# A change to a kernel

A Trainium2 kernel in raw Bass. Each change is traced through the code before it is run; then its result is given, and at the end why.

## The inputs

From the reference program:

~~~python
D_MODEL = 1024
BATCH = 1
SEQ = 256
DEPTH = 1
GRID_W = 64
CTX_LEN = 256
HEAD_DIM = 64
GLA_WIDTH = D_MODEL // 4
RWKV_WIDTH = D_MODEL // 4
SSD_WIDTH = D_MODEL - GLA_WIDTH - RWKV_WIDTH
GLA_HEADS = GLA_WIDTH // HEAD_DIM
GLA_DV = HEAD_DIM
GLA_DK = HEAD_DIM // 2
GLA_KEY_WIDTH = GLA_HEADS * GLA_DK
GLA_GATE_RANK = 16
GLA_GATE_TAU = 16.0
GLA_CHUNK = 16
RWKV_HEADS = RWKV_WIDTH // HEAD_DIM
RWKV_N = HEAD_DIM
RWKV_DECAY_RANK = 32
RWKV_A_RANK = 32
RWKV_GATE_RANK = 64
RWKV_DECAY_SCALE = 0.606531
RWKV_LN_EPS = 64e-5
SSD_HEADS = SSD_WIDTH // HEAD_DIM
SSD_P = HEAD_DIM
SSD_N = 128
SSD_GROUPS = 2
SSD_CONV = 4
SSD_CHUNK = 64
N_EXPERTS = 32
TOP_K = 4
D_FF = D_MODEL
SWIGLU_LIMIT = 7.0
SWIGLU_ALPHA = 1.702
NORM_EPS = 1e-6
GLA_COLS = 2 * GLA_KEY_WIDTH + 2 * GLA_WIDTH + 2 * GLA_GATE_RANK
RWKV_COLS = 3 * RWKV_WIDTH + 2 * RWKV_DECAY_RANK + RWKV_A_RANK + RWKV_GATE_RANK
SSD_XBC = SSD_WIDTH + 2 * SSD_GROUPS * SSD_N
IN_COLS = GLA_COLS + RWKV_COLS + SSD_COLS
~~~

The reference program's inputs, by name, type and shape:

~~~text
x: float32 [1, 256, 1024]
c: float32 [1, 1024]
ctx: float32 [1, 256, 1024]
c_ctx: float32 [1024]
w_ada: float32 [1, 1024, 6144]
b_ada: float32 [1, 6144]
norm1_g: float32 [1, 1024]
norm2_g: float32 [1, 1024]
w_in: float32 [1, 1024, 3280]
gla_gate_w: float32 [1, 2, 16, 128]
gla_gate_b: float32 [1, 2, 128]
gla_norm_g: float32 [1, 4, 64]
rw_mu: float32 [1, 2, 928]
rw_w0: float32 [1, 2, 256]
rw_w2: float32 [1, 2, 32, 256]
rw_a0: float32 [1, 256]
rw_a2: float32 [1, 32, 256]
rw_g2: float32 [1, 64, 256]
rw_kk: float32 [1, 256]
rw_ka: float32 [1, 256]
rw_rk: float32 [1, 4, 64]
rw_lnx_g: float32 [1, 4, 64]
rw_lnx_b: float32 [1, 4, 64]
ssd_conv_w: float32 [1, 4, 1024]
ssd_conv_b: float32 [1, 1024]
ssd_dt_bias: float32 [1, 2, 8]
ssd_a_log: float32 [1, 2, 8]
ssd_d: float32 [1, 8]
ssd_norm_g: float32 [1, 512]
w_out: float32 [1, 1024, 1024]
router_w: float32 [1, 1024, 32]
router_b: float32 [1, 32]
moe_w_gu: float32 [1, 32, 1024, 2048]
moe_b_gu: float32 [1, 32, 2048]
moe_w_down: float32 [1, 32, 1024, 1024]
moe_b_down: float32 [1, 32, 1024]
final_norm_g: float32 [1024]
~~~

## The kernel

This version passes the check below. Parts that the changes do not touch are left out, as marked.

~~~python
from contextlib import ExitStack
import concourse.bass as bass
import numpy as np
from concourse import mybir
from concourse.alu_op_type import AluOpType as ALU
F32 = mybir.dt.float32
I32 = mybir.dt.int32
ACT = mybir.ActivationFunctionType
P = 128
D, L, NT = 1024, 256, 512
KD = D // P
GRID_W = 64
DECAY = 0.606531
E, TOPK, FF, SLOTS = 32, 4, 1024, 64
LOWEST = -3.0e38
EXTRA = L * TOPK // SLOTS
WORDS = 53152
RING = 8
# ... lines 19 to 33 left out
def constants():
    u, t = np.arange(P)[:, None], np.arange(P)[None, :]
    same = u // 64 == t // 64
# ... lines 37 to 46 left out
    last[:, 65] = (np.arange(P) // E + 1) * SLOTS
# ... lines 48 to 58 left out
        self.full, self.free, self.at = full, free, {}
# ... lines 60 to 68 left out
        g, _, before, _ = self.at[name]
# ... lines 70 to 79 left out
        g, _, before, _ = self.at[name]
        eng.wait_ge(self.free[g], before + parts)
    def emptied(self, eng, name):
        g, _, _, after = self.at[name]
# ... lines 84 to 108 left out
    at = {}
# ... lines 110 to 121 left out
DOUBLINGS = 6
# ... lines 123 to 141 left out
def rwkv_round_table():
    t = []
    def both(name, bank, parts=1):
# ... lines 145 to 147 left out
    def prepare(s, part):
        if part == 0:
            both(f"cu{s}", upper)
        if part == 1:
            both(f"ab{s}", lower)
        if part == 2:
            both(f"ak{s}", lower)
        if part == 3:
            both(f"bk{s}", lower)
            both(f"at{s}", upper)
        if part == 4:
            both(f"bv{s}", lower)
    def conclude(s, part):
        if part == 0:
            both(f"qg{s}", lower)
        if part == 1:
            both(f"mt{s}", lower)
        if part == 2:
            both(f"nv{s}", lower)
        if part == 3 and s > 0:
            both(f"rs{2 * s}", lower)
        if part == 4 and s < 3:
            both(f"rs{2 * s + 1}", lower)
        if part == 5 and s >= 2:
            both(f"ol{s}", lower)
    for part in range(4):
        prepare(0, part)
    for s in range(4):
# ... lines 176 to 180 left out
        if s:
            for part in range(5):
                conclude(s - 1, part)
# ... lines 184 to 189 left out
    for part in (0, 1, 2, 3, 5):
        conclude(3, part)
    t.append(("ro", 0, 1))
    return t
def hybrid_block(nc, a):
    with ExitStack() as ctx:
        sem = lambda name: ctx.enter_context(nc.semaphore(name))
        arena = ctx.enter_context(nc.sbuf_tensor("arena", [P, WORDS], F32))
        ints = ctx.enter_context(nc.sbuf_tensor("ints", [P, 2 * EXTRA + 8], I32))
        PS = ctx.enter_context(nc.psum_tensor("PS", [P, 8, 512], F32))
# ... lines 200 to 291 left out
        PLAIN, TURNED, SERIES = 0, 1, 2
# ... lines 293 to 311 left out
        over = lambda first, n: Area(first.offset, first.offset + n)
# ... lines 313 to 328 left out
        hg = mb_.take(2, KD, 2 * SLOTS)
        h2k, bgrow = ma.take(2, D), ma.take(FF)
        bdn, m5r, fgr = bgrow, hg[:, 1].rearrange("p k t -> p (k t)"), held[1][:, 0:D]
        this_e = ma.take(SLOTS)
# ... lines 333 to 339 left out
        after = lambda first, n: Area(first.offset, first.offset + n)
        masks = Area(C_TXB * P, C_IOTA * P)
        m5h, glu, lin, sgm = (masks.take(512) for _ in range(4))
        biases = after(w0b, 768)
        act_, selw = biases.take(512), biases.take(2, 2, SLOTS)
        factors = after(W2A, 1024)
        ye, actT = factors.take(512), factors.take(4, 2, SLOTS)
        rows = after(csil, 768)
        SW, sel = rows.take(2, L), rows.take(2, 2 * SLOTS)
        gT = after(rtw, 256).take(L)
        small_masks = after(C[:, C_SMALL, :], 256)
        rt1, rt2 = small_masks.take(2, E), small_masks.take(2, E)
        left = small_masks.take(2, E + 4)
        BD = slice(64, 64 + E)
        rtwA = lin[:, 0:KD * E].rearrange("p (k e) -> p k e", k=KD)
        r2 = small[:, 46:48]
        partial = glu[:, 0:L]
        msk3 = act_[:, 0:192].rearrange("p (a b) -> p a b", a=2)
        by_half = small[:, 53:57]
        ring_start = first_blocks + [slots[0], slots[2], slots[4]] + [xT.rearrange("p k t -> p (k t)"), after_cat]
        ring = [arena[:, ap.offset:ap.offset + 4096] for ap in ring_start] + held
        result = ring[0][:, 0:2 * D].rearrange("p (a b) -> p a b", a=2)
        full = [sem(f"pair_full{g}") for g in range(5)]
        free = [sem(f"pair_free{g}") for g in range(5)]
        R = Rounds(round_table(), full, free)
        bank_full = [sem(f"bank_full{g}") for g in range(8)]
        bank_free = [sem(f"bank_free{g}") for g in range(8)]
        Q = Rounds(rwkv_round_table(), bank_full, bank_free)
        named = lambda names: [sem(n) for n in names.split()]
        ident_in = sem("ident_in")
        consts_in, params_in, x_in, mats_in, xT_in = named("consts_in params_in x_in mats_in xT_in")
        late_in, hg_part = sem("late_in"), sem("hg_part")
        zeroed = sem("zeroed")
        slot_full = {s: sem(f"slot_full{s}") for s in (0, 1, 2, 3, 4, 5, 12, 13)}
        ring_full = [sem(f"ring_full{r}") for r in range(RING + 2)]
        ring_free = [sem(f"ring_free{r}") for r in range(RING + 2)]
        slot_free = {s: sem(f"slot_free{s}") for s in (0, 1, 2, 3, 4, 5, 12, 13)}
        vec_step, act_step, moe_vec = named("vec_step act_step moe_vec")
        pool_step, kk_norm, shift_init = named("pool_step kk_norm shift_init")
        silu_c, squares1, var1, root_ready, diag_ready, mod_ready = named("silu_c squares1 var1 root_ready diag_ready mod_ready")
        conv_init, conv_silu = named("conv_init conv_silu")
        h_by_vec, h_by_act = named("h_by_vec h_by_act")
        dt_abs, dt_exp, dt_ready, ctx_w, xw_ready = named("dt_abs dt_exp dt_ready ctx_w xw_ready")
        E_ready, w_ready, ssq_ready, sn_std = named("E_ready w_ready ssq_ready sn_std")
        gz_abs, gz_exp, g_ready, gkw_ready, qi_exp, qi_ready = named("gz_abs gz_exp g_ready gkw_ready qi_exp qi_ready")
        lv_arg, lv_exp, lk_ready, level_half, gsq_ready, gn_std, gla_done = named("lv_arg lv_exp lk_ready level_half gsq_ready gn_std gla_done")
        rw_tanh, rz_sig, lw_ready, kk_sq, rw_pre, gate_sig = named(
            "rw_tanh rz_sig lw_ready kk_sq rw_pre gate_sig")
        rw_in, squares_ready, cat_ready, ssd_done = named("rw_in squares_ready cat_ready ssd_done")
        block_parts, out_parts = named("block_parts out_parts")
        first_out, half_by_token, sums_ready = named("first_out half_by_token sums_ready")
        hats_ready, diag_set, series_set = named("hats_ready diag_set series_set")
        rows_ready, = named("rows_ready")
        rt_max, rt_exp, mask_ready, gates_ready, onehot_ready = named("rt_max rt_exp mask_ready gates_ready onehot_ready")
        sel_ready, selw_ready, gathered, hg_ready, glu_ready, sig_ready, act_ready = named(
# ... lines 395 to 401 stand in the diff
                return PS[:, 7, 0:min(n, 512)]
            return PS[:, 2 * g:2 * g + 2, :].rearrange("p a b -> p (a b)")[:, 0:n]
        def bank_of(name):
            return PS[:, 2 * R.group(name) + 1, :]
        def o_of(h):
            return h % 2 * 2 + h // 2
        def bank(name, n=512):
            return PS[:, Q.group(name), 0:n]
        def kept(j):
            return slice(PLAIN, SERIES + 1) if j < DOUBLINGS - 2 else slice(PLAIN, SERIES + 1, 2) if j == DOUBLINGS - 2 else slice(SERIES, SERIES + 1)
        def doubled(name, u, j):
            return PS[:, Q.group(name) + u, 0:384].rearrange("p (m x t) -> p m x t", m=2, x=3)[:, :, kept(j), :]
        def banks(name, n):
            b = Q.group(name)
            return PS[:, b:b + 2, 0:n].rearrange("p b (c y) -> p b c y", c=2)
        def small_mask(i, *shape):
            m = C[:, C_SMALL:C_SMALL + 3, :].rearrange("p a b -> p (a b)")[:, 64 * i:64 * i + 64]
            for _ in shape:
                m = m.unsqueeze(1)
            return m.to_broadcast([P, *shape, 64])
        def tile_of(s, d):
            return TILE_ORDER[d][s]
        def tile_cols(s, d):
            return slice(tile_of(s, d) * P, tile_of(s, d) * P + P)
        def lat_cols(s, d):
            return slice((tile_of(s, d) - 2) * P, (tile_of(s, d) - 1) * P)
        def state(d, i):
            return Nv[d][:, d, :, :] if i == 1 else Sh[d][:, i - 2, :, :]
        def chunk_of(i, d):
            return i % 2 if d == 0 else 1 - i % 2
        def Cb(i, n=1):
            return C[:, i:i + n, :].rearrange("p a b -> p (a b)")
        loads = [(s, 2, "ada", 2 * m) for m, s in enumerate((0, 2, 4, 12))]
        def streamed(kind, n):
            return (2 * ((n + 1) % 2), 2, "in", n) if kind == "in" else (4 + n % 2, 1, "ada", n)
        used, n_ada = [], 8
        for g, names in enumerate(W_GROUPS):
            for name in names:
                for j in range(len(PROJ[name])):
                    if name == names[-1] and j == len(PROJ[name]) - 1:
                        used.append(("in", g))
                    for _ in range(ADA_LOAD_AFTER.get((name, j), 0)):
                        used.append(("ada", n_ada))
                        n_ada += 1
        loads += [streamed(kind, n) for kind, n in (("in", 0), ("ada", 8), ("in", 1), ("ada", 9))]
        loads += [streamed(kind, n + 2) for kind, n in used if n + 2 < (len(W_GROUPS) if kind == "in" else 24)]
        loads += [(2 + n, 1, "out", n) for n in range(4)]
        base = [0] * 14
        holder = [None] * 14
        place, before = {}, {}
        for s, width, kind, n in loads:
            before[kind, n] = sorted({h for h in holder[s:s + width] if h})
            base[s] += 1
# ... lines 455 to 467 left out
        def ring_at(m, i, s, past=False):
            q = PER * i + s
            r, used = q % RING, q // RING
            here = isinstance(m, int) and m == AHEAD
            if here and q in (4, 5):
                return RING + q - 4, 0
            if r in (4, 5) and (here or past):
                used -= 1
            return r, m * 3 + used
# ... lines 477 to 480 left out
        def _(sp):
# ... lines 482 to 484 left out
            def load_ada(n):
                s = place["ada", n][0]
                slot_wait("ada", n)
                if n < 8:
                    first = arena[:, slots[s].offset:slots[s].offset + 4096]
                    sp.dma_start(first, a["ada_first"][n // 2].rearrange("p k c -> p (k c)")).then_inc(slot_full[s], 16)
# ... lines 491 to 509 left out
            def load_slot(r, e, s):
                src = gu_k[bass.ds(e, 1), s, :, :] if s < 4 else dn_k[bass.ds(e, 1), s - 4, :, :]
                sp.dma_start(ring[r], src.rearrange("a p c -> p (a c)")).then_inc(ring_full[r], 16)
            def load_part(r, e, s, x):
                at = slice(512 * x, 512 * x + 512)
                src = gu_k[bass.ds(e, 1), s, :, :].rearrange("a p c -> p (a c)")[:, at]
                sp.dma_start(ring[r][:, at], src).then_inc(ring_full[r] if x == 7 else block_parts, 16)
# ... lines 517 to 544 left out
            for x in range(2):
                sp.dma_start(bgrow[32 * x:32 * x + E, :], a["moe_b_gu"][0, :, FF * x:FF * x + FF]).then_inc(late_in, 16)
# ... lines 547 to 555 left out
            for q in range(RING, PER * GROUP):
                r, used = q % RING, q // RING
                sp.wait_ge(ring_free[r], used)
                load_slot(r, q // PER, q % PER)
            def load_group(m, past=False):
                for i in range(GROUP):
                    for s in range(PER):
                        r, used = ring_at(m, i, s, past)
                        if r < RING:
                            sp.wait_ge(ring_free[r], used)
# ... lines 566 to 573 left out
            with sp.If(extra > 0):
                with sp.Fori(0, extra) as j:
                    e = sp.value_load(ints[0:1, bass.ds(j + 8, 1)], min_val=0, max_val=E - 1)
                    for s in range(PER):
                        r, used = extra_at(j, s)
                        sp.wait_ge(ring_free[r], used)
                        load_slot(r, e, s)
            for i in range(2):
                sp.wait_ge(out_ready, i + 1)
                sp.dma_start(a["out"][0, i * P:(i + 1) * P, :], result[:, i, :]).then_inc(out_done, 16)
            sp.wait_ge(out_done, 32)
# ... lines 585 to 644 left out
        def _(act):
# ... lines 646 to 873 left out
            for half in range(2):
                for t in range(2):
# ... lines 876 to 880 left out
                    act.activation(h2k[:, t, at], pair(f"xk{t}")[:, at], ACT.Square, scale=D ** -0.5,
                                   accum_out=by_half[:, 2 * half + t:2 * half + t + 1]).then_inc(sums_ready, 1)
# ... lines 883 to 899 left out
            def copy_gathered(half, count, buffer, bank):
                act.wait_ge(gathered, count)
                for j in range(4):
                    k = 4 * half + j
                    ins = act.activation(hg[:, buffer, k, :], PS[:, bank, P * j:P * j + P], ACT.Identity,
# ... lines 905 to 914 left out
            def copy_selT(n, buffer):
                act.wait_ge(selT_done, n + 1)
                act.copy(SW[:, buffer, :], PS[:, 3, 0:L]).then_inc(sw_ready, 1)
            def expert(m, i, gathers):
# ... lines 919 to 922 left out
                copy_actT(n, 0, PS[:, 3, 0:256])
                if gathers:
                    copy_gathered(i % 2, n + 3, (i // 2 + 1) % 2, 2)
                copy_actT(n, 1, PS[:, 0, 0:256])
            def extra_expert(j):
                n = j + E
                act.wait_ge(gathered, j + (E + 1))
                for k in range(KD):
                    ins = act.activation(hg[:, 1, k // 2, SLOTS * (k % 2):SLOTS * (k % 2) + SLOTS], PS[:, 2, SLOTS * k:SLOTS * k + SLOTS], ACT.Identity,
# ... lines 932 to 938 left out
                copy_actT(n, 0, PS[:, 3, 0:256])
                copy_actT(n, 1, PS[:, 0, 0:256])
# ... lines 941 to 956 left out
            for i in range(2):
                act.wait_ge(scattered, i + 1)
                act.activation(h2k[:, i, :], PS[:, 4 + 2 * i:6 + 2 * i, :].rearrange("p a b -> p (a b)"), ACT.Square, scale=D ** -0.5,
                               accum_out=small[:, 16 + i:17 + i]).then_inc(f_sq, 1)
                act.wait_ge(f_sq, i + 1)
# ... lines 962 to 978 left out
        def _(dve):
# ... lines 980 to 1342 left out
            def outputs_out(s):
                for d in range(2):
# ... lines 1345 to 1348 left out
                    y = PS[:, Q.group(name):Q.group(name) + 2, 0:256].rearrange("p b (x c t) -> p b x c t", x=2, c=2)
# ... lines 1350 to 1434 left out
            R.arrived(dve, "rt")
            R.drained("rt", dve.tensor_copy(partial, pair("rt", L)))
            dve.wait_ge(sums_ready, 4)
            dve.scalar_tensor_tensor(out=r2, in0=by_half[:, 0:2], scalar=EPS, in1=by_half[:, 2:4], op0=ALU.add, op1=ALU.add).then_inc(sums_ready, 1)
            dve.wait_ge(root_ready, 3)
            run(dve.reciprocal(r2, r2))
            R.arrived(dve, "rs")
            for t in range(2):
                ins = dve.scalar_tensor_tensor(out=lgt[:, t, :], in0=pair("rs")[:, E * t:E * t + E], scalar=r2[:, t:t + 1], in1=router_row,
                                               op0=ALU.mult, op1=ALU.add)
                if t == 0:
                    step(ins)
            R.drained("rs", ins)
            R.emptied(dve, "rs")
            for i in range(2):
                step(dve.max(top8[:, i, :], lgt[:, i, :]))
            settle()
            step(dve.memset(top8[:, :, TOPK:8], LOWEST))
            bce = lambda c: c.to_broadcast([P, 2, E])
            dve.tensor_tensor(rt1, lgt, bce(top8[:, :, 0:1]), ALU.subtract).then_inc(rt_max, 1)
            settle()
            for i in range(2):
                step(dve.match_replace(out=left[:, i, :], in_to_replace=top8[:, i, :], in_values=wide[:, i, :], imm_value=-LOWEST))
            settle()
            dve.tensor_tensor(rt2, left[:, :, 0:E], lgt, ALU.not_equal).then_inc(mask_ready, 1)
            dve.wait_ge(mask_ready, 1)
            dve.tensor_copy(msk3.rearrange("p a (r e) -> p a r e", r=3), rt2.unsqueeze(2).to_broadcast([P, 2, 3, E])).then_inc(mask_ready, 1)
            dve.wait_ge(rt_exp, 1)
            run(dve.tensor_tensor(gates, rt1, rt2, ALU.mult))
            run(dve.tensor_reduce(small[:, 34:36], gates, mybir.AxisListType.X, ALU.add))
            run(dve.reciprocal(small[:, 34:36], small[:, 34:36]))
            dve.tensor_tensor(gates, gates, bce(small[:, 34:36].unsqueeze(2)), ALU.mult).then_inc(gates_ready, 1)
            R.arrived(dve, "pos")
            R.drained("pos", dve.scalar_tensor_tensor(out=spos, in0=pair("pos", 64).rearrange("p (a b) -> p a b", a=2), scalar=1.0, in1=rt2, op0=ALU.add, op1=ALU.mult))
            R.emptied(dve, "pos")
            run(dve.tensor_scalar(spos, spos, -1.0, None, ALU.add))
            slot_ids = C[:, C_IOTA, :][:, 0:SLOTS]
            def select_pair(first):
                for i in range(2):
                    for b in range(2):
                        ins = dve.tensor_scalar(sel[:, i, SLOTS * b:SLOTS * b + SLOTS], slot_ids, spos[:, i, bass.ds(first + b, 1)], r2[:, i:i + 1], ALU.is_equal, ALU.mult)
                        ins.then_inc(sel_ready, 1)
            select_pair(0)
            cd = cand[0:96, :]
            lastc = C[:, C_IOTA, :]
            R.arrived(dve, "gt")
            step(dve.tensor_scalar(cd[:, 0:1], bank_of("gt")[0:96, 256:257], lastc[0:96, 66:67], None, ALU.is_gt))
            R.drained("gt", dve.tensor_copy(gT[BD, :], bank_of("gt")[BD, 0:L]))
            def weigh_tokens(e, pos):
                for i in range(2):
                    ins = dve.tensor_scalar(selw[:, i, :, :], slot_ids.unsqueeze(1).to_broadcast([P, 2, SLOTS]), pos(i), gates[:, i, bass.ds(e, 1)],
                                            ALU.is_equal, ALU.mult)
                    ins.then_inc(selw_ready, 1)
# ... lines 1488 to 1500 stand in the diff
                    dve.wait_ge(moe_vec, at + 1)
                    dve.scalar_tensor_tensor(out=lin[:, cols], in0=lin[:, cols], scalar=1.0, in1=glu[:, cols], op0=ALU.add, op1=ALU.mult).then_inc(moe_vec, 1)
                    dve.wait_ge(moe_vec, at + 2)
                    dve.wait_ge(sig_ready, n * 2 + (half + 1))
                    dve.tensor_tensor(act_[:, cols], lin[:, cols], sgm[:, cols], ALU.mult).then_inc(act_ready, 1)
            def expert(m, i, weighs, selects, closing=None, past=False):
                n = m * GROUP + i
# ... lines 1508 to 1514 stand in the diff
                if selects:
                    dve.wait_ge(gathered, n + 3)
                    select_pair(n + 3)
                if closing:
                    closing()
                r, used = ring_at(m, i, 5, past)
                dve.wait_ge(ring_free[r], used + 1)
                dve.tensor_tensor(ye, PS[:, 3, :], m5h, ALU.mult).then_inc(ye_ready, 1)
            def extra_expert(j, e):
                dve.wait_ge(selT_done, j + E)
                for i in range(2):
                    dve.tensor_scalar(xpos[:, i:i + 1], spos[:, i, bass.ds(e, 1)], ibase[:, bass.ds(j + E, 1)], None, ALU.subtract).then_inc(extra_pos, 1)
                dve.wait_ge(extra_pos, j * 2 + 2)
                for i in range(2):
                    dve.tensor_scalar(sel[:, i, 0:SLOTS], slot_ids, xpos[:, i:i + 1], r2[:, i:i + 1], ALU.is_equal, ALU.mult).then_inc(sel_ready, 1)
                weigh_tokens(e, lambda i: xpos[:, i:i + 1])
                def up_done():
                    r, used = extra_at(j, 3)
                    dve.wait_ge(ring_free[r], used + 1)
                activate(j + E, up_done)
                r, used = extra_at(j, 5)
                dve.wait_ge(ring_free[r], used + 1)
                dve.tensor_tensor(ye, PS[:, 3, :], m5h, ALU.mult).then_inc(ye_ready, 1)
            weigh_tokens(0, pos_of(0))
            dve.wait_ge(late_in, 48)
            R.emptied(dve, "m5")
            dve.tensor_tensor(bdn[BD, :], bdn[BD, :], m5r[BD, :], ALU.mult).then_inc(bias_gated, 1)
            dve.wait_ge(gathered, 2)
            select_pair(2)
            def overflow_places():
                R.arrived(dve, "idx")
                R.drained("idx", dve.tensor_copy(cd[:, 1:2], bank_of("idx")[0:96, 0:1]))
                R.emptied(dve, "idx")
                dve.tensor_scalar(onehot[0:96, :], lastc[0:96, 0:EXTRA], cd[:, 1:2], cd[:, 0:1], ALU.is_equal, ALU.mult).then_inc(onehot_ready, 1)
            def overflow_list():
                R.arrived(dve, "lst")
                step(dve.tensor_copy(ints[:, 0:1], bank_of("lst")[:, 0:1]))
                step(dve.tensor_copy(ints[:, 8:8 + EXTRA], bank_of("lst")[:, 16:16 + EXTRA]))
                dve.wait_ge(zeroed, 2)
                R.drained("lst", dve.tensor_copy(ibase[:, E:E + EXTRA], bank_of("lst")[:, 32:32 + EXTRA]))
            def gains(half):
                R.arrived(dve, f"fg{half}")
                R.drained(f"fg{half}", dve.tensor_copy(fgr[:, 512 * half:512 * half + 512], bank_of(f"fg{half}")))
            LAST = E // GROUP - 1
            with dve.Fori(0, AHEAD) as m:
                for i in range(GROUP):
                    expert(m, i, True, i % 2 == 1)
            for i in range(GROUP):
                expert(AHEAD, i, True, i % 2 == 1, (overflow_places, lambda: gains(0), overflow_list, lambda: gains(1))[i])
            with dve.Fori(AHEAD + 1, LAST) as m:
                for i in range(GROUP):
                    expert(m, i, True, i % 2 == 1, None, True)
            for i in range(GROUP):
# ... lines 1568 to 1576 left out
            for i in range(2):
                y = PS[:, 4 + 2 * i:6 + 2 * i, :].rearrange("p a b -> p (a b)")
                dve.wait_ge(root_ready, 4 + i)
                run(dve.reciprocal(small[:, 42 + i:43 + i], small[:, 18 + i:19 + i]))
                dve.scalar_tensor_tensor(out=result[:, i, :], in0=y, scalar=small[:, 42 + i:43 + i], in1=fgr, op0=ALU.mult, op1=ALU.mult).then_inc(out_ready, 1)
        @block.tensor
        def _(pe):
            owed = []
            def mm(out, lhsT, rhs, start=True, stop=True, skip=False):
                ins = pe.matmul(out, lhsT, rhs, start=start, stop=stop, skip_group_check=skip)
                return ins
# ... lines 1588 to 1597 left out
            def modulation(n):
# ... lines 1599 to 1602 left out
                for j in range(4):
                    at = slots[s].offset + 512 * j + 2048 * (n % 2)
                    ins = mm(pair("ada0")[32 * j:32 * j + 32, 0:512], csil[:, n, :], arena[:, at:at + 512], start=n == 0, stop=n == 7, skip=True)
# ... lines 1606 to 1620 left out
            def modulation_sums(i, part):
                if part == 0:
# ... lines 1623 to 1625 left out
                for m in range(4 * part, 4 * part + 4):
                    ins = mm(pair(f"mt{i}")[:, m:m + 1], mod_products[:, m, :], Cb(C_ONE)[:, 0:1])
                if part == 3:
# ... lines 1629 to 1650 left out
            def time_steps():
                R.claim(pe, "dtp")
                pe.wait_ge(mats_in, 16)
                for k in range(KD):
                    j = k % 4
                    w = dtw_and_next[:, 16 * k:16 * k + 32]
                    ins = mm(pair("dtp")[32 * j:32 * j + 32, 0:512], w, hT[:, k, :], start=k < 4, stop=k >= 4, skip=True)
# ... lines 1658 to 1689 left out
            def level(i, part):
                name = f"l{i}"
                if part == 0:
# ... lines 1693 to 1698 left out
                for s in range(2):
                    t = 1 - s if i == 1 else s
                    for hh in range(2):
                        rows = slice(32 * (2 * part + hh), 32 * (2 * part + hh) + 32)
                        at = 512 * hh + 256 * part + s * P
                        ins = mm(pair(name)[:, at:at + P], src[rows, 0, s * P:s * P + P], src[rows, 1, t * P:t * P + P])
                if part == 0:
# ... lines 1706 to 1791 left out
            def head_pair(q):
# ... lines 1793 to 1801 left out
                for i, ((lo, hi), of) in enumerate(terms):
                    for hh in range(2):
                        h = 2 * q + hh
                        ins = mm(pair(f"yp{q}")[64 * hh:64 * hh + 64, lo:hi], *of(h, slice(64 * h, 64 * h + 64)),
                                 start=i == 0, stop=i == len(terms) - 1, skip=True)
# ... lines 1807 to 1821 left out
            def head_sums(part):
                if part == 0:
# ... lines 1824 to 1828 left out
                for t, cols, terms in sums[2 * part:2 * part + 2]:
                    for i, (m, u) in enumerate(terms):
                        ins = mm(pair("cc")[:, 16 * t + cols.start:16 * t + cols.stop], Cb(m), adt[:, u, cols], start=i == 0, stop=i == len(terms) - 1)
                if part == 3:
# ... lines 1833 to 1840 left out
            def gla_out():
# ... lines 1842 to 1845 left out
                for q in range(2):
                    for p in range(2):
                        h = 2 * q + p
                        for t in range(2):
                            mm(pair("go")[64 * p:64 * p + 64, 256 * q:256 * q + 256], gvk[:, 2 + t, 64 * h:64 * h + 64], att[:, h, t, :],
                               start=t == 0, stop=False, skip=True)
                    for d in range(2):
                        ins = mm(pair("go")[:, 256 * q:256 * q + 256], gSt[:, d, P * q:P * q + P], qI[:, d, :], start=False, stop=d == 1, skip=True)
# ... lines 1854 to 1903 left out
            for part in range(4):
                project_in("rk", 1, range(2 * part, 2 * part + 2))
                modulation_sums(2, part)
# ... lines 1907 to 1946 left out
            for x, rows in enumerate((A2, mod[:, 24:32, 0])):
                for i in range(2):
                    for half in range(2):
                        ins = mm(pair("cr")[64 * half:64 * half + 64, 64 + 8 * x + i:72 + 8 * x + i:2],
                                 Cb(C_ID).rearrange("p (q i) -> p i q", i=2)[:, i, :], rows[:, half:8:2], skip=True)
# ... lines 1952 to 1966 left out
            def mix_matrices(s):
                for d in range(2):
# ... lines 1969 to 1972 left out
                    out = PS[:, Q.group(name):Q.group(name) + 2, :]
# ... lines 1974 to 1982 left out
            def key_matrices(s):
                for d in range(2):
                    name, lat = f"ak{s}{d}", s >= 2
                    Q.claim(pe, name)
                    out = PS[:, Q.group(name):Q.group(name) + 2, :]
# ... lines 1988 to 2019 left out
            def double(s, j, d):
# ... lines 2021 to 2028 left out
                def out(r, u):
                    return PS[halves(u), Q.group(name) + r, 0:384].rearrange("p (m x t) -> p m x t", m=2, x=3)
                for r, u in tiles:
                    mm(out(r, u)[:, :, SERIES, :], ident[halves(r), halves(r)], XT[d][halves(r), s % 2, u, :, SERIES, :], stop=False, skip=True)
                for m in range(2):
                    if j < DOUBLINGS - 1:
                        for r, u in tiles:
                            x = XT[d][halves(r), s % 2, u, m]
                            mm(out(r, u)[:, m, PLAIN, :], x[:, TURNED, :], x[:, PLAIN, :], start=False, stop=False, skip=True)
                    first = TURNED if j < DOUBLINGS - 2 else SERIES
                    for r, u in tiles:
                        x = XT[d][halves(r), s % 2, u, m]
                        ins = mm(out(r, u)[:, m, first:SERIES + 1, :], x[:, PLAIN, :], x[:, first:SERIES + 1, :], start=False, stop=m == 1, skip=True)
# ... lines 2042 to 2055 left out
            def transitions(s, upper):
                for d in range(2):
# ... lines 2058 to 2062 left out
                    out = PS[:, Q.group(name):Q.group(name) + 2, :]
# ... lines 2064 to 2068 left out
            def updates(s):
                for d in range(2):
                    name, tt = f"nv{s}{d}", tile_of(s, d)
                    Q.claim(pe, name)
                    out = PS[:, Q.group(name):Q.group(name) + 2, :]
                    for c in range(2):
                        for x in range(2):
                            for p in range(2):
                                for q in range(2):
                                    h = 2 * c + p
                                    mv = QG[d][halves(q), o_of(h), 0, :] if x else Vt[halves(q), tt, 64 * h:64 * h + 64]
                                    ins = mm(out[halves(p), q, 64 * c:64 * c + 64], bt_of(s, d, 1 - x, q, h), mv, start=x == 0, stop=x == 1, skip=True)
# ... lines 2081 to 2091 left out
            def outputs(s):
                for d in range(2):
                    name, tt = f"ol{s}{d}", tile_of(s, d)
                    Q.claim(pe, name)
                    out = PS[:, Q.group(name):Q.group(name) + 2, :]
                    for c in range(2):
# ... lines 2098 to 2101 left out
                        for x in range(2):
                            for p in range(2):
                                for q in range(2):
                                    h = 2 * c + p
                                    st = QG[d][halves(q), o_of(h), 0, :] if x else Vt[halves(q), tt, 64 * h:64 * h + 64]
                                    ins = mm(out[halves(p), q, P + 64 * c:P + 64 * c + 64], st, (mb if x else mk)[d][halves(q), s - 2, o_of(h), :],
                                             start=x == 0, stop=x == 1, skip=True)
# ... lines 2109 to 2164 left out
            for tt in (2, 3):
                for q in range(2):
                    for c in range(2):
                        at = L * c + P * (tt - 2) + 64 * q
                        for d in range(2):
                            s = TILE_ORDER[d].index(tt)
                            i = 2 * s + (q if d == 0 else 1 - q)
                            for p in range(2):
                                ins = mm(bank("ro")[halves(p), at:at + 64], state(d, i)[halves(p), c, :], rhop[d][halves(p), s - 2, q, c, :],
                                         start=d == 0, stop=d == 1, skip=True)
            Q.filled("ro", ins)
            def project(i, tiles_k):
                for k in tiles_k:
# ... lines 2178 to 2183 left out
                    for j in range(4):
                        m = 4 * i + j
                        ins = mm(pair(f"w{i}")[:, L * j:L * j + L], w[:, m * P:m * P + P], cat[:, k, :],
                                 start=k == 4 and j % 2 == 0, stop=k == 3, skip=True)
# ... lines 2188 to 2204 left out
            for j in (4, 6):
                for k in (2, 3):
                    w = slots[place["out", 1][0]].rearrange("p (k c) -> p k c", k=2)[:, k % 2, :]
                    for m in (j, j + 1):
                        ins = mm(pair("w1")[:, L * (m - 4):L * (m - 4) + L], w[:, m * P:m * P + P], cat[:, k, :], start=False, stop=k == 3, skip=True)
# ... lines 2210 to 2219 left out
            def router_by_block(i):
                if i == 0:
                    R.claim(pe, "rt")
                for k in range(4 * i, 4 * i + 4):
                    j = k % 4
                    ins = mm(pair("rt")[32 * j:32 * j + 32, 0:L], rtwA[:, k, :], xT[:, k, :], start=k < 4, stop=k >= 4, skip=True)
                if i == 1:
                    R.filled("rt", ins)
            def residual(t, i):
                if i == 0:
                    R.claim(pe, f"xk{t}")
                for k in range(4 * i, 4 * i + 4):
                    ins = mm(pair(f"xk{t}")[:, k * P:k * P + P], xT[:, k, t * P:t * P + P], ident, start=k % 4 == 0, stop=False, skip=True)
# ... lines 2233 to 2244 left out
            router_by_block(1)
            R.claim(pe, "rs")
            R.emptied(pe, "rt")
            for t in range(2):
                ins = mm(pair("rs")[:, E * t:E * t + E], partial[:, t * P:t * P + P], C[:, C_IOTA, 96:128])
            R.filled("rs", ins)
            R.claim(pe, "m5")
            R.filled("m5", spread_columns(pair("m5"), lambda k: mod[:, 40 + k, 0:1]))
            R.claim(pe, "pos")
            pe.wait_ge(mask_ready, 1)
            mm(pair("pos")[:, 0:E], Cb(C_TX), rt2[:, 0, :])
            mm(pair("pos")[:, E:2 * E], Cb(C_ONE), rt2[:, 0, :], stop=False)
            R.filled("pos", mm(pair("pos")[:, E:2 * E], Cb(C_TX), rt2[:, 1, :], start=False))
            for name in ("xk0", "xk1"):
                R.emptied(pe, name)
            def scatter(buffer, ts, last=False):
                for t in ts:
                    for half in range(2):
                        rows = slice(64 * half, 64 * half + 64)
                        ins = mm(PS[:, 4 + 2 * t + half, :], SW[rows, buffer, t * P:t * P + P], ye[rows, :], start=False, stop=last, skip=True)
                return ins
            def weighted_bias(t):
                pe.wait_ge(bias_gated, 1)
                for half in range(2):
                    mm(PS[:, 4 + 2 * t + half, :], gT[BD, t * P:t * P + P], bdn[BD, 512 * half:512 * half + 512], start=False, stop=False, skip=True)
            def keep_warm(n, bank=2):
                for _ in range(n):
                    mm(PS[:, bank, 0:P], ident, ident)
            def gather(half, bank):
                for k in range(4):
                    for t in range(2):
                        ins = mm(PS[:, bank, P * k:P * k + P], h2k[:, t, (4 * half + k) * P:(4 * half + k) * P + P], sel[:, t, :], start=t == 0, stop=t == 1)
                ins.then_inc(gathered, 1)
            def up(n, at, hidden, between, by_halves=False):
                for k in range(KD):
                    r, used = at(k // 2)
                    if k % 2 == 0:
                        pe.wait_ge(ring_full[r], used * 16 + 16)
                    if by_halves and k == 4:
                        pe.wait_ge(hg_ready, n + 2)
                        between()
                    w = ring[r][:, 2048 * (k % 2):2048 * (k % 2) + 2048]
                    for x in range(2):
                        for half in range(2):
                            ins = mm(PS[64 * half:64 * half + 64, x, :], hidden(k),
                                     w[:, 1024 * x + 512 * half:1024 * x + 512 * half + 512], start=k == 0, stop=k == 7, skip=True)
                    if k % 2 == 1:
                        ins.then_inc(ring_free[r], 1)
                    if k == 0 and not by_halves:
                        between()
                    if k == 3:
                        pe.wait_ge(te_ready, n + 1)
                        for x in range(2):
# ... lines 2298 to 2303 stand in the diff
                    ins = pe.transpose(PS[:, 3, t * P:t * P + P], selw[:, t, :, :].rearrange("p a b -> p (a b)"), ident)
                ins.then_inc(selT_done, 1)
            def turn(n, half, dst):
                pe.wait_ge(act_ready, n * 2 + (half + 1))
                if half == 0:
                    pe.wait_ge(sw_ready, n + 2)
# ... lines 2310 to 2321 stand in the diff
                            ins = mm(PS[64 * half:64 * half + 64, 3, :], actT[:, k, h, :], w[:, k, 512 * half:512 * half + 512],
                                     start=h == 0 and k == 0, stop=h == 1 and k == 3, skip=True)
                    ins.then_inc(ring_free[r], 1)
            def expert(m, i, gathers, opening=None, aside=None, past=False):
                n = m * GROUP + i
                at = lambda s: ring_at(m, i, s, past)
                first = isinstance(m, int) and n == 0
                def scatter_before():
                    if not first:
                        pe.wait_ge(ye_ready, n + 1)
                        pe.wait_ge(sw_ready, n + 1)
                        scatter((i + 1) % 2, (0,))
# ... lines 2334 to 2340 stand in the diff
                    scatter((i + 1) % 2, (1,))
                turn(n, 0, PS[:, 3, 0:256])
                if gathers:
                    if i % 2 == 0:
                        pe.wait_ge(sel_ready, n * 2 + 8)
                    pe.wait_ge(hg_ready, n + 2)
                    gather(i % 2, 2)
                turn(n, 1, PS[:, 0, 0:256])
                if aside:
                    aside()
                down(n, at)
            def final_gains(half):
                name = f"fg{half}"
                R.claim(pe, name)
                for k in range(4):
                    ins = mm(bank_of(name)[:, k * P:k * P + P], pc[:, 80 + 4 * half + k:81 + 4 * half + k].to_broadcast([P, P]), ident)
                R.filled(name, ins)
            def extra_expert(j):
                n = j + E
                at = lambda s: extra_at(j, s)
                pe.wait_ge(ye_ready, n + 1)
                pe.wait_ge(sw_ready, n + 1)
                scatter(1, (0, 1))
                select_back(n)
                pe.wait_ge(sel_ready, j * 2 + (2 * E + 2))
                for k in range(KD):
                    for t in range(2):
                        ins = mm(PS[:, 2, SLOTS * k:SLOTS * k + SLOTS], h2k[:, t, k * P:k * P + P], sel[:, t, 0:SLOTS], start=t == 0, stop=t == 1)
                ins.then_inc(gathered, 1)
                pe.wait_ge(hg_ready, j + (E + 1))
                packed = hg[:, 1, 0:4, :].rearrange("p k t -> p (k t)")
                up(n, at, lambda k: packed[:, SLOTS * k:SLOTS * k + SLOTS], lambda: None)
                turn(n, 0, PS[:, 3, 0:256])
                turn(n, 1, PS[:, 0, 0:256])
                down(n, at)
            def gates_by_expert():
                R.claim(pe, "gt")
                pe.wait_ge(mask_ready, 2)
                for t in range(2):
                    mm(bank_of("gt")[0:96, 256:257], msk3[:, t, :], C[:, C_ONE, 0:1], start=t == 0, stop=t == 1)
                pe.wait_ge(late_in, 48)
                pe.wait_ge(gates_ready, 1)
                for t in range(2):
                    ins = mm(bank_of("gt")[BD, t * P:t * P + P], gates[:, t, :], ident, skip=True)
                R.filled("gt", ins)
            def overflow_places():
                R.claim(pe, "idx")
                R.filled("idx", mm(bank_of("idx")[0:96, 0:1], C[0:96, C_TX, 0:96], cand[0:96, 0:1]))
            def overflow_list():
                R.claim(pe, "lst")
                pe.wait_ge(onehot_ready, 1)
                mm(bank_of("lst")[:, 0:1], C[0:96, C_ONE, :], cand[0:96, 0:1])
                mm(bank_of("lst")[:, 16:32], C[0:96, C_IOTA, 64:65].to_broadcast([96, P]), onehot[0:96, :])
# ... lines 2394 to 2426 left out
            for t in range(2):
                scatter(1, (t,), last=True).then_inc(scattered, 1)
_KEPT = ["moe_w_gu", "moe_b_gu", "moe_w_down", "moe_b_down"]
def lay_out(inputs):
    one = {name: np.asarray(value)[0] for name, value in inputs.items() if name not in ("c", "c_ctx", "final_norm_g")}
# ... lines 2432 to 2436 left out
    columns = [rows(one["b_ada"]), rows(inputs["c"]), rows(inputs["c_ctx"]), rows(one["norm1_g"]), rows(one["norm2_g"]),
               rows(inputs["final_norm_g"])]
# ... lines 2439 to 2479 left out
~~~

## The check

Each version is built for the chip and then run in the instruction-level simulator with its race detector on. The run must end, and the outputs must be finite and agree with the reference within bounds. A version can fail by a data race, a semaphore race, a deadlock, NaN or inf, wrong values, a read of memory that it has not written, or a refusal by the build. The simulator fills memory that was never written with NaN and refuses most reads of bytes that still belong to an earlier tile.

## Change 1, to the kernel above

~~~diff
--- before.py
+++ after.py
@@ -395,7 +395,7 @@
             "sel_ready selw_ready gathered hg_ready glu_ready sig_ready act_ready")
         ye_ready, selT_done, sw_ready, scattered, bias_gated = named("ye_ready selT_done sw_ready scattered bias_gated")
         actT_done, actT_ready, te_ready, extra_pos = named("actT_done actT_ready te_ready extra_pos")
-        f_sq, out_ready, out_done = named("f_sq out_ready out_done")
+        f_sq, out_ready, out_done, half_up = named("f_sq out_ready out_done half_up")
         def pair(name, n=1024):
             g = R.group(name)
             if g == 4:
@@ -1488,13 +1488,20 @@
                 dve.tensor_copy(this_e[0:2 * E, :], lastc[0:2 * E, bass.ds(e + 96, 1)].to_broadcast([2 * E, SLOTS])).then_inc(te_ready, 1)
             def pos_of(e):
                 return lambda i: spos[:, i, bass.ds(e, 1)]
-            def activate(n, up_done):
-                up_done()
+            def activate(n, up_done, by_halves=False):
+                if not by_halves:
+                    up_done()
                 for half in range(2):
                     cols = slice(256 * half, 256 * half + 256)
                     at = n * 4 + 2 * half
                     by_rest = lambda ap: ap[:, cols].rearrange("p (k q) -> p q k", k=2)
                     of_half = lambda x: PS[:, x, :].rearrange("p (q k) -> p q k", k=4)[:, :, 2 * half:2 * half + 2]
+                    if by_halves:
+                        of_half = lambda x: PS[:, half, 256 * x:256 * x + 256].rearrange("p (q k) -> p q k", k=2)
+                        if half == 0:
+                            dve.wait_ge(half_up, 1)
+                        else:
+                            up_done()
                     dve.tensor_scalar(by_rest(glu), of_half(0), LIMIT, None, ALU.min).then_inc(glu_ready, 1)
                     dve.tensor_scalar(by_rest(lin), of_half(1), LIMIT, -LIMIT, ALU.min, ALU.max).then_inc(moe_vec, 1)
                     dve.wait_ge(glu_ready, n * 2 + (half + 1))
@@ -1508,7 +1515,7 @@
                 def up_done():
                     r, used = ring_at(m, i, 3, past)
                     dve.wait_ge(ring_free[r], used + 1)
-                activate(n, up_done)
+                activate(n, up_done, isinstance(m, int) and n == E - 1)
                 if weighs:
                     dve.wait_ge(selT_done, n + 1)
                     weigh_tokens(n + 1, pos_of(n + 1))
@@ -2298,6 +2305,33 @@
                             for half in range(2):
                                 mm(PS[64 * half:64 * half + 64, x, :], this_e[32 * x:32 * x + E, :],
                                    bgrow[32 * x:32 * x + E, 512 * half:512 * half + 512], start=False, stop=False, skip=True)
+            def up_by_halves(n, at, hidden, between):
+                by_half = lambda ap, hf: ap.rearrange("p (q k) -> p q k", k=4)[:, :, 2 * hf:2 * hf + 2]
+                def part(k, hf):
+                    w = ring[at(k // 2)[0]][:, 2048 * (k % 2):2048 * (k % 2) + 2048]
+                    for x in range(2):
+                        for half in range(2):
+                            ins = mm(PS[64 * half:64 * half + 64, hf, 256 * x:256 * x + 256].rearrange("p (q k) -> p q k", k=2), hidden(k),
+                                     by_half(w[:, 1024 * x + 512 * half:1024 * x + 512 * half + 512], hf),
+                                     start=k == 0 and x == 0, stop=k == 7, skip=True)
+                    return ins
+                for j in range(4):
+                    r, used = at(j)
+                    pe.wait_ge(ring_full[r], used * 16 + 16)
+                    for k, hf in ((2 * j, 0), (2 * j + 1, 0), (2 * j, 1), (2 * j + 1, 1)) if j == 3 else ((2 * j, 0), (2 * j, 1), (2 * j + 1, 0), (2 * j + 1, 1)):
+                        ins = part(k, hf)
+                        if (k, hf) == (7, 0):
+                            ins.then_inc(half_up, 1)
+                    ins.then_inc(ring_free[r], 1)
+                    if j == 0:
+                        between()
+                    if j == 1:
+                        pe.wait_ge(te_ready, n + 1)
+                        for hf in range(2):
+                            for x in range(2):
+                                for half in range(2):
+                                    mm(PS[64 * half:64 * half + 64, hf, 256 * x:256 * x + 256].rearrange("p (q k) -> p q k", k=2), this_e[32 * x:32 * x + E, :],
+                                       by_half(bgrow[32 * x:32 * x + E, 512 * half:512 * half + 512], hf), start=False, stop=False, skip=True)
             def select_back(n):
                 pe.wait_ge(selw_ready, n * 2 + 2)
                 for t in range(2):
@@ -2310,12 +2344,14 @@
                 for c in range(2):
                     ins = pe.transpose(dst[:, c * P:c * P + P], act_[:, (2 * half + c) * P:(2 * half + c + 1) * P], ident)
                 ins.then_inc(actT_done, 1)
-            def down(n, at):
+            def down(n, at, second_turn=None):
                 for h in range(2):
                     r, used = at(4 + h)
                     pe.wait_ge(ring_full[r], used * 16 + 16)
                     w = ring[r].rearrange("p (k c) -> p k c", k=4)
                     for k in range(4):
+                        if h == 0 and k == 2 and second_turn:
+                            second_turn()
                         if h == 0 and k % 2 == 0:
                             pe.wait_ge(actT_ready, n * 2 + (k // 2 + 1))
                         for half in range(2):
@@ -2334,7 +2370,14 @@
                     select_back(n)
                 if i % 2 == 0:
                     pe.wait_ge(hg_ready, n + (1 if first else 2))
-                up(n, at, lambda k: hg[:, i // 2, k, SLOTS * (i % 2):SLOTS * (i % 2) + SLOTS], scatter_before, first)
+                tokens_of = lambda k: hg[:, i // 2, k, SLOTS * (i % 2):SLOTS * (i % 2) + SLOTS]
+                if isinstance(m, int) and n == E - 1:
+                    up_by_halves(n, at, tokens_of, scatter_before)
+                    scatter((i + 1) % 2, (1,))
+                    turn(n, 0, PS[:, 3, 0:256])
+                    down(n, at, lambda: turn(n, 1, PS[:, 0, 0:256]))
+                    return
+                up(n, at, tokens_of, scatter_before, first)
                 if opening:
                     opening()
                 if not first:
~~~

### Trace

1. The hunks, in order.
 - Names: `half_up` is a new semaphore.
 - `activate` gains `by_halves`. It reads `PS[:, half, 256*x:256*x+256]` and waits on `half_up` for half 0, and on `up_done` for half 1.
 - DVE `expert` passes the flag for `n == E - 1`, that is n = 31.
 - PE `up_by_halves` is new. It writes banks 0 and 1 with the layout bank = column half, columns 256x = gate/up.
 - `down` gains `second_turn`, called at h = 0, k = 2.
 - PE `expert` branches at n = 31 and returns early.

2. Does the branch fire alike on both engines? Both test `isinstance(m, int) and n == E - 1`. The last group is unrolled with GROUP = 4 and LAST = 7, giving 28 + 3 = 31 at i = 3. Its calls are in left-out lines on both sides. The early return skips `opening`, `gathers` and `aside`. At n = 31 no expert 33 remains to gather. Whether an `opening` or `aside` was passed there cannot be read.

3. Shapes.
 - The output `[64, 256]` under `"p (q k) -> p q k", k=2` is 64 x 128 x 2. The weights, 512 columns under k=4 and cut at `2*hf:2*hf+2`, are 128 x 2.
 - DVE: `of_half` with k=2 gives 128 x 2, and `by_rest(glu)` of 256 columns also gives 128 x 2.
 - For hf = 1, q = 5, weight columns 22 and 23 go to bank 1 columns 10 and 11. The former `of_half(0)` for half 1 read columns 22 and 23 of bank 0. The values match.

4. Do the start flags lose a partial sum? `start=k == 0 and x == 0`. On bank 0 the order is x=0/half 0 (partitions 0-63, clears), x=0/half 1 (64-127, clears), then x=1 without start. The Trainium skill's PSUM page says the start matmul clears the bits of the whole bank in the written quadrants, so x=1 at k=0 finds clear bits in columns 256-511 and overwrites. Later k accumulate. Bank 1 goes the same way. The bias at j = 1 comes after k = 0..3, so it adds. Sums are right.

5. `half_up` and the early read. For j = 3 the order is (6,0), (7,0), (6,1), (7,1), with the increment on the last matmul of (7,0). Matmuls complete in program order, so bank 0 is final at value 1. PE afterwards writes bank 1, then banks 6 and 7 in `scatter((i + 1) % 2, (1,))`, then bank 3. DVE reads bank 0 only. Half 1 waits on ring slot 5's `ring_free`, incremented after (7,1), then reads bank 1. The single increment and the single wait of 1 admit no ambiguity. Ordered.

6. Ring counts. Each j waits `used * 16 + 16` once and increments `ring_free` once, on its last matmul and before `between()`. The old `up` incremented once at each odd k. Totals agree. `between` waits for `ye_ready` 32 and `sw_ready` 32; these come from expert 30 and do not depend on expert 31's up. No cycle.

7. `down` with `second_turn`. At k = 0 PE waits `actT_ready` ≥ 63, so ACT has emptied bank 3 before the down product begins there. At k = 2 `turn(n, 1, PS[:, 0, 0:256])` waits `act_ready` ≥ 64, then transposes into bank 0. DVE's half-0 reads of bank 0 are over by then: `act_ready` follows `moe_vec` and `sig_ready`. Next PE waits `actT_ready` ≥ 64. ACT issues `copy_actT(n, 0, ...)` and then `copy_actT(n, 1, ...)`; neither needs PE to have finished down. Bank 3's accumulation is untouched by the bank 0 transposes. h = 1 reuses actT after both waits.

8. Earlier occupants of banks 0 and 1. Expert 30's copy from bank 0 preceded its `actT_ready` 62, awaited by PE in its own `down`. Expert 30's DVE reads of bank 1 preceded `act_ready`, awaited in `turn`. Clean.

9. The bias matmuls of `up_by_halves`: which rows of the array and which banks? The lines are `PS[64 * half:64 * half + 64, hf, 256 * x:...]` with `this_e[32 * x:32 * x + E, :]`. E = 32, so x=0 takes SBUF partitions 0-31 and x=1 takes 32-63. The Trainium skill's TensorE page derives the row tile from the operand's start partition: row tiles 0 and 32. By hand for hf = 0:
 - x=0, half 0: rows 0-31, bank 0, partitions 0-63, columns 0-255
 - x=0, half 1: rows 0-31, bank 0, partitions 64-127
 - x=1, half 0: rows 32-63, bank 0, partitions 0-63, columns 256-511
 - x=1, half 1: rows 32-63, bank 0, partitions 64-127

 In the old `up` the bank was `x`, so row tile 0 wrote bank 0 and row tile 32 wrote bank 1. Now both row tiles write one bank in the same quadrants, back to back.

10. Does anything order them? There is no wait between these eight matmuls. The TensorE page says matmuls of different row groups run concurrently, starting a few nanoseconds apart. The PSUM page says different row tiles cannot access one PSUM bank at the same time and that software must keep them apart; it measures a collision error for two TensorE writes from different row tiles into one bank and quadrant. Disjoint columns (0-255 against 256-511) do not help, because the clash is by bank and quadrant. Each matmul streams 256 columns, so x=1/half 0 can start while x=0/half 0 still writes partitions 0-63 of bank 0. Queue order alone does not separate them.

11. Is such a pairing closed elsewhere? Other row-tiled code puts each row tile into its own bank: `scatter` uses `4 + 2 * t + half` for rows `64 * half`, `level` puts `hh` at `512 * hh`, and `updates` uses `out[halves(p), q, ...]` with operands at `halves(q)`. `ro` shares a bank, but with row tile p writing partitions `halves(p)`, in other quadrants. The new bias is the one place printed in the change where two row tiles meet back to back in a bank and quadrant. The full-height matmuls around it use all rows, so they overlap neither row tile.

12. Weighing. Values, start bits, semaphore counts and the split of `down` close. The fault that stays open is the bias: unordered writes by row tiles 0 and 32 into bank 0, then again into bank 1, on every schedule that reaches expert 31. It gives a PSUM bank conflict, if the checker tracks PE row tiles; otherwise the arithmetic is right. The forecast is a bank conflict reported as a data race.

Verdict before the run: it fails with a data race (chance of passing: 40 in 100).

### Result

The version failed with a data race.

~~~text
PsumBankConflict: PSUM bank conflict (core 0): PE WRITE(PS) and the earlier PE WRITE(PS) both use PSUM bank 0, partitions 0-31, and nothing orders them: the earlier instruction is PE instruction #4587 and engine PE is only synchronized with PE instructions through #4550. PSUM collision: two Tensor Engine matmuls from different row tiles (stationary operands at SBUF partitions 0 and 32, tiling mode 32x64) write the same PSUM bank quadrant (partitions 0-63 and 0-63) without ordering. The PE array runs different row tiles of one tiling mode concurrently; on trn2 this is NRT error 1004 (PSUM_COLLISION) at 4 or more fp32 columns per matmul and silently wrong sums at 1-2 columns.
Prior Instruction I-7801 :  PE Matmult wait:S[te_ready]>=32 out=[dt.float32@PS_set:[[4096, 64], [1, 256]]] in=[dt.float32@arena_set+25006:[[53152, 32], [4, 128], [1, 2]], dt.float32@arena_set+26030:[[53152, 32], [1, 64]]] start_tensor_calc=False stop_tensor_calc=False tile_size=(32, 64) tile_position=(0, 0) 
Current Instruction I-7803 :  PE Matmult out=[dt.float32@PS_set+256:[[4096, 64], [1, 256]]] in=[dt.float32@arena_set+1725870:[[53152, 32], [4, 128], [1, 2]], dt.float32@arena_set+1726894:[[53152, 32], [1, 64]]] start_tensor_calc=False stop_tensor_calc=False tile_size=(32, 64) tile_position=(32, 0) 
~~~

## Trying a fix

Steps 9 and 10 found it: I-7801 is the `x=0` bias matmul at position (0, 0), I-7803 the `x=1` one at (32, 0), both writing bank 0, partitions 0-63. This repair makes row tile 32 wait for row tile 0's completion in both banks.

~~~diff
--- before.py
+++ after.py
@@ -1500,5 +1500,5 @@
                         of_half = lambda x: PS[:, half, 256 * x:256 * x + 256].rearrange("p (q k) -> p q k", k=2)
                         if half == 0:
-                            dve.wait_ge(half_up, 1)
+                            dve.wait_ge(half_up, 2)
                         else:
                             up_done()
@@ -2328,9 +2328,13 @@
                     if j == 1:
                         pe.wait_ge(te_ready, n + 1)
-                        for hf in range(2):
-                            for x in range(2):
+                        for x in range(2):
+                            if x == 1:
+                                pe.wait_ge(half_up, 1)
+                            for hf in range(2):
                                 for half in range(2):
-                                    mm(PS[64 * half:64 * half + 64, hf, 256 * x:256 * x + 256].rearrange("p (q k) -> p q k", k=2), this_e[32 * x:32 * x + E, :],
-                                       by_half(bgrow[32 * x:32 * x + E, 512 * half:512 * half + 512], hf), start=False, stop=False, skip=True)
+                                    bias = mm(PS[64 * half:64 * half + 64, hf, 256 * x:256 * x + 256].rearrange("p (q k) -> p q k", k=2), this_e[32 * x:32 * x + E, :],
+                                              by_half(bgrow[32 * x:32 * x + E, 512 * half:512 * half + 512], hf), start=False, stop=False, skip=True)
+                            if x == 0:
+                                bias.then_inc(half_up, 1)
             def select_back(n):
                 pe.wait_ge(selw_ready, n * 2 + 2)
~~~

All four row-tile-0 bias matmuls precede the increment, and row tile 32 starts only after the wait, so neither bank has the two in flight. `half_up` now reaches 1 at the bias and 2 at (7, 0). The second increment follows PE's wait, and DVE waits for 2, so no semaphore race or early read arises. The sums keep their terms. The remaining risk is a fault later in expert 31 that the conflict hid, in `down` or left-out lines. Chance of passing: 87 in 100.

The patched version passed the check.

The run confirms that the conflict is gone and that nothing else in expert 31 fails the check; the patched version was not run on a chip. The patch cures the fault: the wait counts the completion of the last `x == 0` bias matmul, and the DVE threshold of 2 keeps the early read behind (7, 0). It gives up the overlap of the two row tiles' bias matmuls; the column halves and `second_turn` stay.

## Why change 1 failed

The rule that decides is the PSUM page's: different row tiles must not write one bank and quadrant at the same time, and software has to order them. Before the change the bias output was `PS[64 * half:64 * half + 64, x, :]`, so each row tile had its own bank and needed no wait. A chip would be harmed too: the page measured error 1004 at 4 or more fp32 columns per matmul, and these write 256.

The trace in hindsight. The forecast was right, and steps 9 and 10 decided it. Step 11 is false in "Other row-tiled code puts each row tile into its own bank": in `level`, `at = 512 * hh + 256 * part + s * P` with rows `32 * (2 * part + hh)` sends row tiles 0 (part 0) and 64 (part 1) of hh = 0 to one bank; what separates them is in left-out lines. Steps 2, 6 and 7 rest partly on left-out lines: the calls for n = 31, the increments that bring `ye_ready` and `sw_ready` to 32, and the body of `copy_actT`. The first run settles step 12's doubt whether the checker tracks row tiles. The patched version's pass bears out steps 4 to 8 as far as the check reaches.

To carry over. When a change moves matmul outputs between PSUM banks, list for each short-K matmul the start partition of its stationary operand. Two of one tiling mode that start in different row tiles and write one bank and quadrant must be ordered, even at disjoint columns: the later one has to come after an explicit drain or after a wait, direct or through another engine, that covers the earlier one's completion. Giving each row tile its own bank or quadrant, as the code did before the change, makes that wait unnecessary.
